# A change to a kernel

A Trainium2 kernel in raw Bass. Each change is traced through the code before it is run; then its result is given, and at the end why.

## The inputs

From the reference program:

~~~python
D_MODEL = 1024
BATCH = 1
SEQ = 1024
DEPTH = 1
N_META = 16
D_INNER = 2 * D_MODEL
D_ATTN = D_INNER // 4
D_CONV = D_INNER // 4
D_SSM = D_INNER // 2
ATTN_HEADS = 4
ATTN_QK_DIM = D_ATTN // (2 * ATTN_HEADS)
ATTN_V_DIM = 2 * ATTN_QK_DIM
SCONV_WIDTH = 3
SSM_HEAD_DIM = 64
SSM_HEADS = D_SSM // SSM_HEAD_DIM
SSM_GROUPS = 4
SSM_STATE = 128
SSM_CONV_WIDTH = 4
SSM_CONV_DIM = D_SSM + 2 * SSM_GROUPS * SSM_STATE
CHUNK = 128
N_PAD = CHUNK - N_META
NORM_EPS = 1e-5
MASK_VALUE = -1e30
IN_SPLIT_SIZES = (D_ATTN, D_ATTN, D_ATTN, D_ATTN,
                  D_CONV, D_CONV, D_CONV, D_CONV,
                  D_SSM, SSM_CONV_DIM, SSM_HEADS)
N_IN = sum(IN_SPLIT_SIZES)
IN_SPLIT_POINTS = tuple(int(s) for s in np.cumsum(IN_SPLIT_SIZES)[:-1])
kernel_name = "hybrid_diffattn_shortconv_ssd_meta"
_drawn_inputs = setup_inputs
def setup_inputs(seed: int = 0) -> dict:
    key = jax.random.key(seed)
    ks = jax.random.split(key, 16)
    nrm = jax.random.normal
    dt0 = jnp.exp(jax.random.uniform(ks[11], (DEPTH, SSM_HEADS), minval=math.log(1e-3), maxval=math.log(1e-1)))
    return {
        "x": nrm(ks[0], (BATCH, SEQ, D_MODEL), jnp.float32),
        "meta_tokens": nrm(ks[1], (N_META, D_MODEL), jnp.float32),
        "norm_w": 1.0 + 0.02 * nrm(ks[2], (DEPTH, D_MODEL), jnp.float32),
        "w_in": nrm(ks[3], (DEPTH, D_MODEL, N_IN), jnp.float32) * D_MODEL ** -0.5,
        "w_out": nrm(ks[4], (DEPTH, D_INNER, D_MODEL), jnp.float32) * D_INNER ** -0.5,
        "attn_lambda": 0.1 * nrm(ks[5], (DEPTH, 4, ATTN_QK_DIM), jnp.float32),
        "attn_norm_w": 1.0 + 0.02 * nrm(ks[6], (DEPTH, ATTN_V_DIM), jnp.float32),
        "sconv_w": nrm(ks[7], (DEPTH, SCONV_WIDTH, D_CONV), jnp.float32) * SCONV_WIDTH ** -0.5,
        "ssm_conv_w": nrm(ks[8], (DEPTH, SSM_CONV_WIDTH, SSM_CONV_DIM), jnp.float32) * SSM_CONV_WIDTH ** -0.5,
        "ssm_conv_b": 0.02 * nrm(ks[9], (DEPTH, SSM_CONV_DIM), jnp.float32),
        "ssm_a_log": jnp.log(jax.random.uniform(ks[10], (DEPTH, SSM_HEADS), minval=1.0, maxval=16.0)),
        "ssm_dt_bias": dt0 + jnp.log(-jnp.expm1(-dt0)),
        "ssm_d": 1.0 + 0.02 * nrm(ks[12], (DEPTH, SSM_HEADS), jnp.float32),
        "ssm_norm_w": 1.0 + 0.02 * nrm(ks[13], (DEPTH, D_SSM), jnp.float32),
        "final_norm_w": 1.0 + 0.02 * nrm(ks[14], (D_MODEL,), jnp.float32),
    }
def setup_inputs(seed=0):
    import zlib
    import numpy as np
    out = dict(_drawn_inputs(seed))
    spreads = {}
    factors = {'norm_w': 2.699,
     'attn_lambda': 23.9,
     'attn_norm_w': 64.0,
     'ssm_conv_b': 29.152,
     'ssm_d': 64.0,
     'ssm_norm_w': 39.976,
     'final_norm_w': 8.251}
    for name, (base, spread) in spreads.items():
        noise = np.random.default_rng([zlib.crc32(name.encode()), seed]).standard_normal(out[name].shape)
        drawn = base * np.exp(spread * noise) if base else spread * noise
        out[name] = __import__('jax').numpy.asarray(drawn.astype(out[name].dtype))
    for name, factor in factors.items():
        out[name] = (out[name] * factor).astype(out[name].dtype)
    return out
~~~

## The kernel

This version passes the check below. Parts that the changes do not touch are left out, as marked.

~~~python
import math
from contextlib import ExitStack
import numpy as np
import concourse.bass as bass
from concourse import mybir
F32 = mybir.dt.float32
F32R = mybir.dt.float32r
BF16 = mybir.dt.bfloat16
ALU = mybir.AluOpType
ACT = mybir.ActivationFunctionType
AX = mybir.AxisListType
P = 128
D = 1024
T = 1024
META = 16
L = META + T
PIECES = 3
PW = 348
LP = PIECES * PW
KD = D // P
N_IN = 7184
HEADS = 4
QK = 64
QB = T // P
CH = QB + 1
SH = 16
R = SH // HEADS
HD = 64
GW = R * HD
OB = 4
XT = D // P
KO = 2 * D // P
HALF = D // 2
EPS = 1e-5
LAM_INIT = 0.8 - 0.6 * math.exp(-0.3 * 0)
MASK = -1e30
O_TOP = 2.0 ** 64
C_Q, C_K, C_V, C_G, C_CB, C_CC, C_CH, C_GC = (512 * n for n in range(8))
C_Z, C_XS, C_B, C_C, C_DT = 4096, 5120, 6144, 6656, 7168
TILES = [(C_Q, P), (C_K, P), (C_V, P), (C_G, P), (C_XS, GW), (C_XS + P, GW), (C_B, P), (C_C, P),
         (C_Z, GW), (C_Z + P, GW), (C_CB, P), (C_CC, P), (C_CH, P), (C_GC, P)]
NT = len(TILES)
(TQ, TK, TV, TG, TXS0, TXS1, TB, TC, TZ0, TZ1, TCB, TCC, TCH, TGC) = range(NT)
PZ = TZ0 * PIECES
PPI = (NT - 2) * PIECES + QB
def first_piece(t):
    return t * PIECES if t <= TZ0 else PZ + QB + (t - TCB) * PIECES
def tile_of(p):
    return divmod(p, PIECES) if p < PZ else (TCB + (p - PZ - QB) // PIECES, (p - PZ - QB) % PIECES)
R_CW, R_CB, R_SW, R_SN, R_NW, R_AN, R_END = 0, 64, 80, 92, 100, 108, 109
def schedule(last):
    out = []
    def add(name, arg=0, d=0):
        if not (last and d):
            out.append((name, arg, d))
    def ahead(name, t, d):
        add(name, t % NT, d + t // NT)
    def half_pieces(tiles, d):
        units = []
        for t in tiles:
            for tc in range(PIECES):
                for h in range(2):
                    p = first_piece(t) + tc
                    u = []
                    if (tc, h) == (0, 0):
                        u += [("load", t + 2, d), ("split", t + 1, d)]
                        if t == TXS0:
                            u.append(("params", 0, d))
                    u.append(("project", (p, h), d))
                    if h == 1:
                        u.append(("piece", p, d))
                        if tc == PIECES - 1 and TXS0 <= t <= TC:
                            u.append(("taps", t, d))
                    if (tc, h) == (1, 0) and TXS0 < t <= TC:
                        u.append(("gate_taps", t - 1, d))
                    units.append(u)
        return units
    def filler(units, slots):
        state = [0, 0.0]
        def fill(weight=1.0):
            state[1] += weight
            while state[0] < len(units) and state[0] < len(units) * state[1] / slots - 1e-9:
                for name, arg, d in units[state[0]]:
                    if name in ("load", "split"):
                        ahead(name, arg, d)
                    else:
                        add(name, arg, d)
                state[0] += 1
        return fill
    fill = filler(half_pieces([TG, TXS0, TXS1, TB, TC], 0), sum(ATT_FILL))
    for s in range(QB + 1):
        f = ATT_FILL[s] / 3
        if s < QB:
            add("scores", (s, 0))
        if s == 0:
            add("turn_v")
        fill(f)
        if s >= 2:
            add("attn_out", s - 2)
        if s >= 1:
            add("turn", s - 1)
        if s < QB:
            add("exp", (s, 0))
        fill(f)
        if s < QB:
            add("scores", (s, 1))
            add("exp", (s, 1))
        if s >= 1 and s < QB:
            add("values", s - 1)
        if s < QB:
            add("mix", s)
        fill(f)
    add("gate_taps", TC)
    add("split", TZ1)
    add("load", TCB)
    add("load", TCC)
    add("z", 1)
    add("values", QB - 1)
    add("decay", 1)
    add("chunk", 0)
    add("z", 2)
    add("attn_out", QB - 1)
    add("store_attn")
    units = [[("z", a, 0)] for a in range(3, QB + 1)]
    units[-1].append(("split", TCB, 0))
    conv = half_pieces([TCB, TCC, TCH, TGC], 0)
    conv[-1].append(("conv", 0, 0))
    if last:
        for n in range(len(conv)):
            if ("split", TGC, 0) in conv[n]:
                conv[n].append(("out_load", 0, 0))
        conv[-1] += [("out_split", n, 0) for n in range(OB)]
        units += conv
    else:
        units += conv + half_pieces([TQ, TK, TV], 1)
    slots = LAST_FILL if last else SCAN_FILL
    fill = filler(units, sum(slots))
    for c in range(1, CH + 3):
        f = slots[c - 1] / 3
        if c < CH:
            add("chunk", c)
# ... lines 142 to 144 left out
        if c - 1 < CH:
            add("scan", c - 1)
            if 0 < c < CH - 1:
                add("carry", c)
        if c + 1 < CH:
            add("decay", c + 1)
        fill(f)
        if 1 <= c - 2 < CH:
            add("ssm_out", c - 2)
        fill(f)
    add("store_ssm")
    return out
ATT_FILL = (2, 2, 2, 2, 2, 2, 2, 2, 2)
SCAN_FILL = (1,) * 10 + (0,)
LAST_FILL = (1,) * 9 + (0, 0)
BODY = schedule(False)
LAST = schedule(True)
AHEAD = [("load", 0, 1), ("load", 1, 1), ("split", 0, 1)] + [s for s in BODY if s[2] == 1 and s[:2] not in (("load", 0), ("load", 1), ("split", 0))]
DVE_OWN = 82
class Chain:
    def __init__(self, sem, per):
        self.sem, self.per, self.base, self.n, self.before = sem, per, 0, 0, None
    def begin(self, i):
        if self.before is None:
            self.before = self.n
        self.base, self.n = self.before + i * self.per, 0
    def end(self):
        assert self.n == self.per, self.n
    def __call__(self, eng, ins):
        self.n += 1
        ins.then_inc(self.sem, 1)
        eng.wait_ge(self.sem, self.base + self.n)
def token_cols(c):
    return (0, META) if c == 0 else (META + P * (c - 1), META + P * c)
def build(nc, x, meta_tokens, norm_w, w_in, w_out, attn_lambda, attn_norm_w, sconv_w, ssm_conv_w,
# ... lines 180 to 184 left out
    with ExitStack() as ctx:
        def sb(name, shape, dt=F32):
            return ctx.enter_context(nc.sbuf_tensor(name, shape, dt))
        def sem(name):
            return ctx.enter_context(nc.semaphore(name))
# ... lines 190 to 196 left out
        taken = [0]
        def part(n):
            taken[0] += n
            return work[:, taken[0] - n:taken[0]]
# ... lines 201 to 216 left out
        y_hi = u_hi[:, :, :].rearrange("p k n -> p (k n)")[:, 0:OB * T].rearrange("p (b n) -> p b n", b=OB)
        y_lo = u_lo[:, :, :].rearrange("p k n -> p (k n)")[:, 0:OB * T].rearrange("p (b n) -> p b n", b=OB)
        wo_raw = w_raw[:, :, :, :].rearrange("p b k n -> p (b k n)").rearrange("p (b n) -> p b n", b=OB)
        wo_hi = w_hi[:, :, :, :].rearrange("p b k n -> p (b k n)").rearrange("p (b n) -> p b n", b=OB)
        wo_lo = w_lo[:, :, :, :].rearrange("p b k n -> p (b k n)").rearrange("p (b n) -> p b n", b=OB)
# ... lines 222 to 225 left out
        conv_b_s = sb("conv_b_s", [P, LP])
        conv_u = sb("conv_u", [P, 2 + LP])
        conv_g = sb("conv_g", [P, LP])
        conv_y = sb("conv_y", [P, T])
# ... lines 230 to 239 left out
        state = sb("state", [P, GW])
# ... lines 241 to 257 left out
        par_cw = sb("par_cw", [P, 4, 4])
        par_cb = sb("par_cb", [P, 4])
        par_cbh = sb("par_cbh", [P, 4])
        par_sw = sb("par_sw", [P, 3])
# ... lines 262 to 275 left out
        def few(n):
            used[0] += n
            return small[:, used[0] - n:used[0]]
# ... lines 279 to 297 left out
        ps = ctx.enter_context(nc.psum_tensor("ps", [P, 8, 512], F32))
# ... lines 299 to 344 left out
        bank_free = [sem("bank_free0"), sem("bank_free1")]
# ... lines 346 to 351 left out
        raw_free = sem("raw_free")
# ... lines 353 to 370 left out
        o_tr = sem("o_tr")
        attn_ok = sem("attn_ok")
        attn_st = sem("attn_st")
        convg_ok = sem("convg_ok")
        convg_st = sem("convg_st")
# ... lines 376 to 380 left out
        x_free = sem("x_free")
# ... lines 382 to 397 left out
        y_lo_ok = sem("y_lo_ok")
        wo_lo_ok = sem("wo_lo_ok")
        out_k = sem("out_k")
        x_res = sem("x_res")
        out_bank = sem("out_bank")
        h_ok = sem("h_ok")
# ... lines 404 to 418 left out
        def _(eng):
            def load_x(r):
                if r >= 2:
                    eng.wait_ge(x_tr, r - 1)
                if r == 0:
                    eng.dma_start(prob[0][0:META, 0:D], meta_tokens).then_inc(x_in[0], 16)
                else:
                    eng.dma_start(prob[r % 2][:, 0:D], x_rows[(r - 1) * P:r * P, :]).then_inc(x_in[r % 2], 16)
# ... lines 427 to 449 left out
            x_tiles = x_rows.rearrange("(t p) d -> p t d", p=P)
            def load_out(half, k, b):
                eng.dma_start(y_raw[:, b, :], y_dram[bass.ds(k * P, P), :]).then_inc(yw_in[b], 16)
                eng.dma_start(wo_raw[:, b, :], w_out_rows[bass.ds(k * P, P), half * HALF:(half + 1) * HALF]).then_inc(yw_in[b], 16)
            def iteration(i, steps):
                for step, a, d in steps:
                    it = i + d
                    if step == "load":
                        at, by = TILES[a]
                        eng.wait_ge(w_lo_ok, it * NT + a + 1)
                        eng.dma_start(w_raw[:, a % 2, :, :], w_in_t[:, :, bass.ds(it * by + at, P)]).then_inc(w_in_ok[a % 2], 16)
                    elif step == "store_attn":
                        eng.wait_ge(attn_ok, it * QB + QB + 1)
                        eng.dma_start(y_dram[bass.ds(it * P, P), :], gate[:, META:L]).then_inc(attn_st, 16)
                    elif step == "conv":
                        eng.wait_ge(convg_ok, it + 2)
                        eng.dma_start(y_dram[bass.ds(it * P + HEADS * P, P), :], conv_y[:, :]).then_inc(convg_st, 16)
                    elif step == "decay":
                        eng.wait_ge(seg_ok, it * QB + max(a - 2, 0) + 1)
                        eng.dma_start(acum_b[:, a % 2, :, :],
                                      acum_dram[bass.ds(it * R, R), a * P:(a + 1) * P].partition_broadcast(P)).then_inc(acum_in[a % 2], 16)
                    elif step == "store_ssm":
                        eng.wait_ge(ys_ok, it * QB + QB + 1)
                        for t in range(2):
                            eng.dma_start(y_dram[bass.ds(it * GW + (2 * HEADS + t) * P, P), :], ys[:, t, :]).then_inc(ssm_st, 16)
                    elif step == "out_load":
                        eng.wait_ge(attn_st, 16 * HEADS + 16)
                        eng.wait_ge(s_done, HEADS * 2 * QB + 1)
                        eng.wait_ge(v_tr, HEADS + 1)
                        eng.wait_ge(w_lo_ok, HEADS * NT + 2)
                        for b in range(OB):
                            load_out(0, b, b)
# ... lines 482 to 484 left out
            iteration(HEADS - 1, LAST)
            def load_group(half, g):
                for b in range(OB):
                    n = half * KO + OB * g + b
                    eng.wait_ge(y_lo_ok, n - OB + 2)
                    eng.wait_ge(wo_lo_ok, n - OB + 2)
                    load_out(half, OB * g + b, b)
            eng.wait_ge(convg_st, 16 * HEADS + 16)
            eng.wait_ge(ssm_st, 32 * HEADS + 16)
            eng.wait_ge(scan_done, HEADS * CH + 1)
            eng.wait_ge(g_ok, HEADS * QB + 1)
            eng.dma_start(w_fin, final_norm_w.partition_broadcast(P)).then_inc(x_res, 16)
            with eng.Fori(1, KO // OB) as g:
# ... lines 498 to 508 left out
        def _(eng):
# ... lines 510 to 523 left out
            eng.memset(m_half[:, :], -0.5).then_inc(consts, 1)
            eng.memset(u_hi[:, :, L:LP].bitcast(F32), 0.0).then_inc(consts, 1)
            eng.memset(u_lo[:, :, L:LP].bitcast(F32), 0.0).then_inc(consts, 1)
            eng.wait_ge(consts, 8)
            def power(n, to, of, rows_=P):
                return eng.tensor_tensor(to[0:rows_, n:n + 1], of[0:rows_, n:n + 1], m_half[0:rows_, :], ALU.pow)
            def x_power(r):
                eng.wait_ge(x_ms, r + 1)
                power(r % 2, rs, ms, META if r == 0 else P).then_inc(x_rs, 1)
            x_power(0)
            for r in range(CH):
# ... lines 535 to 538 left out
                eng.wait_ge(u_hi_ok, r + 1)
                eng.tensor_tensor(u_lo[:, :, a:b], src, u_hi[:, :, a:b].bitcast(F32), ALU.subtract).then_inc(u_lo_ok, 1)
            eng.wait_ge(w_hi_ok, 1)
            eng.tensor_tensor(wd_lo, wd_raw, wd_hi.bitcast(F32), ALU.subtract).then_inc(w_lo_ok, 1)
            def low_w(n, b):
                eng.wait_ge(yw_hi, n + 1)
                eng.tensor_tensor(wo_lo[:, b, :], wo_raw[:, b, :], wo_hi[:, b, :].bitcast(F32), ALU.subtract).then_inc(wo_lo_ok, 1)
            def iteration(i, steps):
                for step, a, d in steps:
                    it = i + d
                    if step == "split":
                        eng.wait_ge(w_hi_ok, it * NT + a + 2)
                        eng.tensor_tensor(w_lo[:, a % 2, :, :], w_raw[:, a % 2, :, :],
                                          w_hi[:, a % 2, :, :].bitcast(F32), ALU.subtract).then_inc(w_lo_ok, 1)
                    elif step == "attn_out":
                        eng.wait_ge(o_ms_ok, it * QB + a + 2)
                        power(0, o_rs, o_ms).then_inc(o_rs_ok, 1)
                    elif step == "chunk" and a < CH - 1:
                        n = META if a == 0 else P
                        eng.wait_ge(xdt_ok, it * CH + a + 1)
                        eng.wait_ge(scan_done, it * CH + max(a - 1, 0) + 1)
                        eng.tensor_tensor(xdd[0:n, a % 2, :].rearrange("p (r d) -> p r d", r=R),
                                          xdt[0:n, a % 2, :].rearrange("p (r d) -> p r d", r=R),
                                          sg[0:n, 2, a, :].unsqueeze(2).to_broadcast([n, R, HD]), ALU.mult).then_inc(xdd_ok, 1)
                    elif step == "carry":
                        eng.wait_ge(state_ok, it * (CH - 1) + a + 1)
                        eng.tensor_tensor(state_d[:, :].rearrange("p (r d) -> p r d", r=R),
                                          state[:, :].rearrange("p (r d) -> p r d", r=R),
                                          sg[:, 4, a, :].unsqueeze(2).to_broadcast([P, R, HD]), ALU.mult).then_inc(sd_ok, 1)
                    elif step == "norm":
                        eng.wait_ge(z_ms_ok, it * QB + a + 1)
                        power(a % 2, z_rs, z_ms).then_inc(z_rs_ok, 1)
                    elif step == "out_split":
                        low_w(a, a)
# ... lines 573 to 583 left out
        def _(eng):
            def x_square(r):
                n = META if r == 0 else P
                eng.wait_ge(x_in[r % 2], 16 * (r // 2 + 1))
                eng.wait_ge(x_ms, max(r - 1, 0))
                eng.wait_ge(x_sq, r)
                eng.activation(th_tile[0:n, 0:D], prob[r % 2][0:n, 0:D], ACT.Square,
                               accum_out=ss[0:n, r % 2:r % 2 + 1]).then_inc(x_sq, 1)
            x_square(0)
            for r in range(CH):
# ... lines 594 to 597 left out
                eng.wait_ge(u_prod, r + 1)
                eng.copy(u_hi[:, :, a:b], src).then_inc(u_hi_ok, 1)
            eng.wait_ge(lam_sum, 1)
            eng.activation(lam_s[:, 2:4], lam_s[:, 0:2], ACT.Exp).then_inc(lam_exp, 1)
# ... lines 602 to 612 left out
            def high(n, b):
                eng.wait_ge(yw_in[b], (n - b) * (32 // OB) + 32)
                eng.copy(y_hi[:, b, :], y_raw[:, b, :])
                eng.copy(wo_hi[:, b, :], wo_raw[:, b, :]).then_inc(yw_hi, 1)
# ... lines 617 to 741 left out
        def _(eng):
# ... lines 743 to 757 left out
            def x_mean(r):
                n = META if r == 0 else P
                eng.wait_ge(x_sq, r + 1)
                eng.tensor_scalar(ms[0:n, r % 2:r % 2 + 1], ss[0:n, r % 2:r % 2 + 1], 1.0 / D, EPS, ALU.mult, ALU.add).then_inc(x_ms, 1)
            def x_scale(r):
                n = META if r == 0 else P
                eng.wait_ge(x_rs, r + 1)
                eng.tensor_scalar(prob[r % 2][0:n, 0:D], prob[r % 2][0:n, 0:D], rs[0:n, r % 2:r % 2 + 1], None, ALU.mult).then_inc(x_n, 1)
# ... lines 766 to 819 left out
            eng.tensor_copy(dt_row[:, 4 * P:8 * P], ps[0:SH, 6, :])
            eng.tensor_copy(dt_row[:, 8 * P:9 * P], ps[0:SH, 7, 0:P]).then_inc(acum_row, 1)
            eng.wait_ge(stat_e, 1)
            own(eng, eng.tensor_scalar(stat[:, 2:4, :, :], stat[:, 2:4, :, :], 0.5, None, ALU.mult))
            eng.wait_ge(acum_st, 16)
            def low_y(n, b):
                eng.wait_ge(yw_hi, n + 1)
                eng.tensor_tensor(y_lo[:, b, :], y_raw[:, b, :], y_hi[:, b, :].bitcast(F32), ALU.subtract).then_inc(y_lo_ok, 1)
            def iteration(i, steps):
                for step, a, d in steps:
# ... lines 830 to 847 left out
                    elif step == "piece":
# ... lines 849 to 852 left out
                        if t == TK:
                            eng.wait_ge(piece_done, it * PPI + a + 2)
                            eng.wait_ge(s_done, it * 2 * QB + 1)
                            eng.tensor_copy(k_t[:, cols], src).then_inc(done, 1)
                        elif t == TG:
                            eng.wait_ge(attn_st, it * 16 + 16)
                            eng.wait_ge(th_ok, it * 6 + tc + 1)
                            eng.scalar_tensor_tensor(gate[:, cols], th_piece[:, a % 2, :], 1.0, src, ALU.add, ALU.mult).then_inc(done, 1)
                        elif t == TCH:
                            eng.wait_ge(piece_done, it * PPI + a + 2)
                            eng.wait_ge(bank_free[(a - PIECES) % 2], it * (PPI // 2) + (a - PIECES) // 2 + 2)
                            c2 = slice(2 + tc * PW, 2 + (tc + 1) * PW)
                            eng.tensor_tensor(conv_u[:, c2], src, conv_u[:, c2], ALU.mult).then_inc(done, 1)
                        elif t == TGC:
                            eng.wait_ge(th_ok, it * 6 + 3 + tc + 1)
                            eng.scalar_tensor_tensor(conv_g[:, cols], th_piece[:, a % 2, :], 1.0, src, ALU.add, ALU.mult).then_inc(done, 1)
                    elif step == "taps":
                        n = a - TXS0
                        dst = (xs[:, 0, :], xs[:, 1, :], b_t, c_t)[n]
                        src = raws[n % 2]
                        for b in range(2):
                            eng.wait_ge(bank_free[b], it * (PPI // 2) + (PIECES * (a + 1) + 1 - b) // 2 + 1)
                        own(eng, eng.tensor_scalar(dst, src[:, 0:LP], par_cw[:, 0, n:n + 1], par_cb[:, n:n + 1], ALU.mult, ALU.add))
                        for j in range(1, 4):
                            ins = eng.scalar_tensor_tensor(dst, src[:, j:j + LP], par_cw[:, j, n:n + 1], dst, ALU.mult, ALU.add)
                            if j < 3:
                                own(eng, ins)
                        ins.then_inc(raw_free, 1)
                    elif step == "gate_taps":
                        n = a - TXS0
                        dst = (xs[:, 0, :], xs[:, 1, :], b_t, c_t)[n]
                        eng.wait_ge(thc_ok, it * 4 + n + 1)
                        eng.scalar_tensor_tensor(dst, th_tile[:, :], 1.0, dst, ALU.add, ALU.mult).then_inc(conv_ok, 1)
                    elif step == "turn_v":
                        eng.wait_ge(v_tr, it + 2)
                        eng.tensor_copy(v_blk[:, 0:4, :], t_ps[0][:, :]).then_inc(v_blk_ok, 1)
                    elif step == "scores":
# ... lines 890 to 893 left out
                        if s > 0:
                            eng.wait_ge(exp_ok, n - 1 + 1)
                        eng.tensor_reduce(mx[:, m:m + 1], s_ps[:, 0:nk], AX.X, ALU.max, negate=True).then_inc(max_ok, 1)
                    elif step == "mix":
                        nk = P * (a + 1) + META
# ... lines 899 to 907 left out
                        eng.tensor_copy(a_t[:, 0:nb, :], t_ps[0][:, 0:nb * P]).then_inc(a_t_ok, 1)
                    elif step == "values":
                        b = a % 2
                        eng.wait_ge(o_done, it * QB + a + 1)
                        own(eng, eng.tensor_scalar(o_n, o_ps[:, P:2 * P], rinv[:, b, 0:1], O_TOP, ALU.mult, ALU.min))
                        eng.tensor_scalar(o_n, o_n, -O_TOP, O_TOP ** -0.5, ALU.max, ALU.mult).then_inc(o_c_ok, 1)
                    elif step == "attn_out":
                        n = it * QB + a
                        b = a % 2
                        eng.wait_ge(o_sq, n + 2)
                        own(eng, eng.tensor_scalar(o_fit[:, :], o_ss[:, :], O_TOP, None, ALU.is_lt))
                        eng.tensor_scalar(o_ms[:, :], o_ss[:, :], 1.0 / P, EPS / O_TOP, ALU.mult, ALU.add).then_inc(o_ms_ok, 1)
                        eng.wait_ge(o_rs_ok, n + 1)
                        eng.tensor_scalar(o_n, o_n, o_rs[:, 0:1], o_fit[:, 0:1], ALU.mult, ALU.mult).then_inc(o_n_ok, 1)
                        eng.wait_ge(o_tr, n + 1)
                        ca, cb = token_cols(a + 1)
                        eng.scalar_tensor_tensor(gate[:, ca:cb], o_ps[:, 2 * P:3 * P], a_norm[:, 0:1], gate[:, ca:cb],
                                                 ALU.mult, ALU.mult).then_inc(attn_ok, 1)
                    elif step == "conv":
                        eng.wait_ge(convg_st, it * 16 + 16)
                        own(eng, eng.tensor_scalar(conv_y[:, :], conv_u[:, META:META + T], par_sw[:, 0:1], None, ALU.mult))
                        for j in range(1, 3):
                            own(eng, eng.scalar_tensor_tensor(conv_y[:, :], conv_u[:, META + j:META + j + T], par_sw[:, j:j + 1],
                                                              conv_y[:, :], ALU.mult, ALU.add))
                        own(eng, eng.tensor_tensor(conv_y[:, :], conv_y[:, :], conv_b_s[:, META:L], ALU.mult))
                        eng.scalar_tensor_tensor(conv_y[:, :], conv_y[:, :], 0.5, conv_g[:, META:L], ALU.mult, ALU.mult).then_inc(convg_ok, 1)
                    elif step == "decay":
                        eng.wait_ge(acum_in[a % 2], it * 64 + 16 * ((a + 1) // 2))
                        eng.wait_ge(scan_done, it * CH + max(a - 1, 0) + 1)
                        for r in range(R):
                            ins = eng.tensor_scalar(lmat[:, a % 2, r, :], acum_b[:, a % 2, r, :], sg[:, 1, a, r:r + 1], 0.0,
                                                    ALU.subtract, ALU.min)
                        ins.then_inc(seg_ok, 1)
                    elif step == "chunk":
# ... lines 942 to 949 left out
                        if a > 0:
                            eng.tensor_tensor(xd[:, b, :].rearrange("p (r d) -> p r d", r=R), x3,
                                              dg[:, :].unsqueeze(2).to_broadcast([P, R, HD]), ALU.mult)
                            own(eng, eng.scalar_tensor_tensor(cbm[:, b, :], x_ps[b][:, 3 * P:4 * P], 0.25, tri[:, :], ALU.mult, ALU.mult))
                        eng.tensor_copy(b_n[0:n, b, :], x_ps[b][0:n, 2 * P:3 * P]).then_inc(x_free, 1)
                        if a > 0:
                            eng.wait_ge(l_ok, it * QB + a)
# ... lines 957 to 959 left out
                    elif step == "z":
# ... lines 961 to 964 left out
                        eng.scalar_tensor_tensor(z_n[:, a - 1, :], th_piece[:, p % 2, 0:GW], 1.0, pb[p % 2][:, 0:GW],
                                                 ALU.add, ALU.mult).then_inc(bank_free[p % 2], 1)
                    elif step == "scan":
                        b = a % 2
                        eng.wait_ge(scan_done, it * CH + a + 2)
                        if a == 0:
                            eng.tensor_copy(state[:, :], st_ps[:, 0:GW]).then_inc(state_ok, 1)
                        elif a < CH - 1:
                            eng.wait_ge(sd_ok, it * (CH - 2) + a)
                            eng.tensor_tensor(state[:, :], state_d[:, :], st_ps[:, 0:GW], ALU.add).then_inc(state_ok, 1)
                        if a > 0:
                            own(eng, eng.tensor_tensor(y_a[:, :].rearrange("p (r d) -> p r d", r=R),
# ... lines 977 to 997 left out
            def add_bank(half, t):
                eng.wait_ge(out_bank, half * QB + t + 1)
                h = h_res[:, t, half * HALF:(half + 1) * HALF]
                eng.tensor_tensor(h, ps[:, t, :], h, ALU.add).then_inc(h_ok, 1)
# ... lines 1002 to 1018 left out
            def finish(t):
                eng.wait_ge(f_rs_ok, t + 1)
                eng.scalar_tensor_tensor(h_res[:, t, HALF:D], h_res[:, t, HALF:D], f_rs[:, t:t + 1], w_fin[:, HALF:D], ALU.mult, ALU.mult).then_inc(f_ok, 1)
# ... lines 1022 to 1028 left out
        def _(eng):
            def turn(dst, src, n=P):
                return eng.transpose(dst, src, ident[0:n, 0:n])
            eng.wait_ge(consts, 8)
# ... lines 1033 to 1042 left out
            eng.wait_ge(lam_row, 1)
            eng.matmul(o_ps[:, 0:1], ones[0:1, :], lam_s[0:1, 5:6], start=True, stop=True).then_inc(lam_pe, 1)
            def project(dst, m, cols, wh, wl, ks=range(KD)):
                terms = [(wh, u_hi), (wh, u_lo), (wl, u_hi)]
                for k in ks:
                    for n, (w, u) in enumerate(terms):
                        ins = eng.matmul(dst, w[:, k, 0:m], u[:, k, cols], start=(k == 0 and n == 0), stop=(k == KD - 1 and n == 2))
                return ins
            eng.wait_ge(u_lo_ok, CH)
            eng.wait_ge(w_lo_ok, 1 + 1)
            for tc in range(PIECES):
                if tc == 2:
                    eng.wait_ge(lam_ok, 1)
                project(ps[0:SH, 5 + tc, 0:PW], SH, slice(tc * PW, (tc + 1) * PW), wd_hi, wd_lo).then_inc(dt_pe, 1)
            eng.wait_ge(dt_row_ok, 1)
            for c in range(CH):
# ... lines 1059 to 1061 left out
            eng.matmul(o_ps[:, 0:CH * SH], tri[:, :], sp[:, 4, :], start=True, stop=True)
            eng.matmul(o_ps[:, CH * SH:2 * CH * SH], ones[:, :], sp[:, 4, :], start=True, stop=True).then_inc(cum_pe, 1)
            eng.wait_ge(acum_ok, 1)
            eng.wait_ge(stat_x, 1)
            for c in range(CH):
                ins = turn(ps[0:SH, 5 + c // 4, (c % 4) * P:(c % 4 + 1) * P], stat[:, 1, c, :])
            ins.then_inc(acum_tr, 1)
            eng.wait_ge(acum_row, 1)
            def iteration(i, steps):
                for step, a, d in steps:
                    it = i + d
                    if step == "project":
                        p, h = a
                        t, tc = tile_of(p)
                        if (tc, h) == (0, 0):
                            eng.wait_ge(w_lo_ok, it * NT + t + 3)
                        if h == 0:
                            eng.wait_ge(bank_free[p % 2], it * (PPI // 2) + p // 2 + 1)
                        ins = project(pb[p % 2][:, 0:PW], P, slice(tc * PW, (tc + 1) * PW), w_hi[:, t % 2], w_lo[:, t % 2],
                                      range(h * KD // 2, (h + 1) * KD // 2))
                        if h == 1:
                            ins.then_inc(piece_done, 1)
                    elif step == "turn_v":
                        for b in range(2):
                            eng.wait_ge(bank_free[b], it * (PPI // 2) + (PIECES * (TV + 1) + 1 - b) // 2 + 1)
                        eng.wait_ge(ys_ok, it * QB + 1)
                        eng.wait_ge(state_ok, it * (CH - 1) + 1)
# ... lines 1089 to 1092 left out
                    elif step == "scores":
                        s, m = a
                        n = it * 2 * QB + 2 * s + m
                        if (s, m) == (0, 0):
                            for b in range(2):
                                eng.wait_ge(bank_free[b], it * (PPI // 2) + PIECES * (TK + 1) // 2 + 1)
                            eng.wait_ge(x_free, it * CH + 1)
                            eng.wait_ge(y_gated, it * QB + 1)
                        eng.wait_ge(exp_ok, n + 1)
                        qa, qb = token_cols(s + 1)
                        q = q_map[m][:, qa:qb]
                        for at in range(0, (s + 1) * P, 512):
# ... lines 1105 to 1107 left out
                            if last:
                                eng.matmul(s_ps[:, s * P:(s + 1) * P], ident_b[:, :], mask_b[:, :], start=False, stop=True)
                        eng.matmul(s_ps[:, (s + 1) * P:(s + 1) * P + META], q, k_t[:, 0:META], start=True, stop=True).then_inc(s_done, 1)
                    elif step == "turn":
                        eng.wait_ge(mix_ok, it * QB + a + 2)
# ... lines 1113 to 1121 left out
                    elif step == "values":
                        eng.wait_ge(a_t_ok, it * QB + a + 2)
                        eng.wait_ge(a_m_ok, it * QB + a + 2)
                        for n in range(a + 1):
                            eng.matmul(o_ps[:, P:2 * P], a_t[:, n, :], v_blk[:, n, :], start=(n == 0), stop=False)
                        eng.matmul(o_ps[:, P:2 * P], a_meta[:, :], v_meta, start=False, stop=True).then_inc(o_done, 1)
                    elif step == "attn_out":
                        eng.wait_ge(o_n_ok, it * QB + a + 1)
                        turn(o_ps[:, 2 * P:3 * P], o_n).then_inc(o_tr, 1)
                    elif step == "chunk":
                        n = META if a == 0 else P
# ... lines 1133 to 1137 left out
                        if a >= 2:
                            eng.wait_ge(x_free, it * CH + a - 1 + 1)
                        for t in range(2):
                            turn(x_ps[b][0:n, t * P:(t + 1) * P], xs[:, t, ca:cb])
# ... lines 1142 to 1145 left out
                    elif step == "z":
                        p = PZ + a - 1
                        ca, cb = token_cols(a)
                        if a == 1:
                            eng.wait_ge(w_lo_ok, it * NT + TZ1 + 2 + 1)
                        eng.wait_ge(bank_free[p % 2], it * (PPI // 2) + p // 2 + 1)
                        terms = [(u_hi, w_hi), (u_hi, w_lo), (u_lo, w_hi)]
                        for k in range(KD):
# ... lines 1154 to 1156 left out
                    elif step == "scan":
# ... lines 1158 to 1168 left out
                            ins = eng.matmul(y_ps[b][:, GW:2 * GW], c_t[:, ca:cb], state[:, :], start=True, stop=True)
                        if a < CH - 1:
                            eng.wait_ge(xdd_ok, it * (CH - 1) + a + 2)
                            eng.wait_ge(x_free, it * CH + a + 2)
                            ins = eng.matmul(st_ps[:, 0:GW], b_n[0:n, b, :], xdd[0:n, b, :], start=True, stop=True)
                        ins.then_inc(scan_done, 1)
                    elif step == "ssm_out":
                        eng.wait_ge(y_n_ok, it * QB + a)
                        eng.wait_ge(ys_ok, it * QB + a - 1 + 1)
                        turn(yt_ps[:, 0:P], y_n[:, a % 2, 0:P])
                        turn(yt_ps[:, P:2 * P], y_n[:, a % 2, P:2 * P]).then_inc(y_tr, 1)
            iteration(-1, AHEAD)
            with eng.Fori(0, HEADS - 1) as i:
                iteration(i, BODY)
            iteration(HEADS - 1, LAST)
            def multiply(n, b, t, first, last):
                terms = [(y_hi, wo_hi), (y_hi, wo_lo), (y_lo, wo_hi)]
                for m, (y, w) in enumerate(terms):
                    ins = eng.matmul(ps[:, t, :], y[:, b, t * P:(t + 1) * P], w[:, b, :], start=(first and m == 0),
                                     stop=(last and m == 2), skip_group_check=True)
                return ins
            def out_tile(n, b, half, first):
                eng.wait_ge(y_lo_ok, n + 2)
                eng.wait_ge(wo_lo_ok, n + 2)
                for t in range(QB):
                    if first and half == 1:
                        eng.wait_ge(h_ok, t + 1)
                    ins = multiply(n, b, t, first, False)
                ins.then_inc(out_k, 1)
            for b in range(2):
                eng.wait_ge(bank_free[b], HEADS * PPI // 2 + 1)
            eng.wait_ge(y_gated, HEADS * QB + 1)
            eng.wait_ge(ys_ok, HEADS * QB + 1)
            for half in range(2):
                for b in range(OB):
                    out_tile(half * KO + b, b, half, b == 0)
                with eng.Fori(1, KO // OB - 1) as g:
                    for b in range(OB):
                        out_tile(half * KO + OB * g + b, b, half, False)
                at = (half + 1) * KO - OB
                for b in range(OB - 2):
                    out_tile(at + b, b, half, False)
                eng.wait_ge(y_lo_ok, at + OB + 1)
                eng.wait_ge(wo_lo_ok, at + OB + 1)
                for t in range(QB):
                    for b in range(OB - 2, OB):
                        ins = multiply(at + b, b, t, False, b == OB - 1)
                    ins.then_inc(out_bank, 1)
_INS = ["x", "meta_tokens", "norm_w", "w_in", "w_out", "attn_lambda", "attn_norm_w", "sconv_w", "ssm_conv_w",
        "ssm_conv_b", "ssm_a_log", "ssm_dt_bias", "ssm_d", "ssm_norm_w", "final_norm_w"]
def kernel(**inputs):
# ... lines 1220 to 1223 left out
    for name in _INS:
        a = np.ascontiguousarray(inputs[name])
        arrays[f"in_{name}"] = a
        args.append(nc.dram_tensor(f"in_{name}", a.shape, mybir.dt.from_np(a.dtype), kind="ExternalInput").ap())
    args.append(nc.dram_tensor("out_0", (1, T, D), F32, kind="ExternalOutput").ap())
    args.append(nc.dram_tensor("y_scratch", (2 * D, T), F32, kind="Internal").ap())
    args.append(nc.dram_tensor("acum_scratch", (SH, CH * P), F32, kind="Internal").ap())
# ... lines 1231 to 1234 left out
~~~

## The check

Each version is built for the chip and then run in the instruction-level simulator with its race detector on. The run must end, and the outputs must be finite and agree with the reference within bounds. A version can fail by a data race, a semaphore race, a deadlock, NaN or inf, wrong values, a read of memory that it has not written, or a refusal by the build. The simulator fills memory that was never written with NaN and refuses most reads of bytes that still belong to an earlier tile.

## Change 1, to the kernel above

~~~diff
--- before.py
+++ after.py
@@ -56,83 +56,94 @@
     def ahead(name, t, d):
         add(name, t % NT, d + t // NT)
     def half_pieces(tiles, d):
-        units = []
+        units = [[] for _ in range(len(tiles) * PIECES * 2)]
+        tail = [[] for _ in range(6)]
+        places = units + tail
+        n = 0
         for t in tiles:
+            units[n] += [("load", t + 2, d), ("split", t + 1, d)]
+            if t == TXS0:
+                units[n].append(("params", 0, d))
             for tc in range(PIECES):
-                for h in range(2):
-                    p = first_piece(t) + tc
-                    u = []
-                    if (tc, h) == (0, 0):
-                        u += [("load", t + 2, d), ("split", t + 1, d)]
-                        if t == TXS0:
-                            u.append(("params", 0, d))
-                    u.append(("project", (p, h), d))
-                    if h == 1:
-                        u.append(("piece", p, d))
-                        if tc == PIECES - 1 and TXS0 <= t <= TC:
-                            u.append(("taps", t, d))
-                    if (tc, h) == (1, 0) and TXS0 < t <= TC:
-                        u.append(("gate_taps", t - 1, d))
-                    units.append(u)
-        return units
+                p = first_piece(t) + tc
+                units[n].append(("project", (p, 0), d))
+                units[n + 1] += [("project", (p, 1), d), ("piece", p, d)]
+                n += 2
+            if TXS0 <= t <= TC:
+                for tap in range(4):
+                    places[n - 1 + tap].append(("taps", (t, tap), d))
+                places[n + 3].append(("gate_taps", t, d))
+            if t == TGC:
+                for part in range(5):
+                    places[n - 1 + part].append(("conv", part, d))
+        return units, tail
     def filler(units, slots):
         state = [0, 0.0]
         def fill(weight=1.0):
             state[1] += weight
             while state[0] < len(units) and state[0] < len(units) * state[1] / slots - 1e-9:
-                for name, arg, d in units[state[0]]:
-                    if name in ("load", "split"):
-                        ahead(name, arg, d)
-                    else:
-                        add(name, arg, d)
+                emit(units[state[0]])
                 state[0] += 1
         return fill
-    fill = filler(half_pieces([TG, TXS0, TXS1, TB, TC], 0), sum(ATT_FILL))
+    def emit(unit):
+        for name, arg, d in unit:
+            if name in ("load", "split"):
+                ahead(name, arg, d)
+            else:
+                add(name, arg, d)
+    units, tail = half_pieces([TG, TXS0, TXS1, TB, TC], 0)
+    units[-1] += [("split", TZ1, 0), ("load", TCB, 0), ("load", TCC, 0)]
+    fill = filler(units, sum(ATT_FILL))
     for s in range(QB + 1):
         f = ATT_FILL[s] / 3
         if s < QB:
             add("scores", (s, 0))
         if s == 0:
             add("turn_v")
-        fill(f)
         if s >= 2:
             add("attn_out", s - 2)
+        fill(f)
         if s >= 1:
             add("turn", s - 1)
         if s < QB:
             add("exp", (s, 0))
+        if s == QB:
+            emit(tail[0])
+            emit(tail[1])
+            add("z", 1)
         fill(f)
         if s < QB:
             add("scores", (s, 1))
             add("exp", (s, 1))
-        if s >= 1 and s < QB:
+        if s >= 1:
             add("values", s - 1)
         if s < QB:
             add("mix", s)
+        if s >= 1:
+            add("o_norm", s - 1)
         fill(f)
-    add("gate_taps", TC)
-    add("split", TZ1)
-    add("load", TCB)
-    add("load", TCC)
-    add("z", 1)
-    add("values", QB - 1)
-    add("decay", 1)
+    add("z", 2)
+    emit(tail[2])
+    emit(tail[3])
+    add("z", 3)
     add("chunk", 0)
-    add("z", 2)
     add("attn_out", QB - 1)
     add("store_attn")
-    units = [[("z", a, 0)] for a in range(3, QB + 1)]
+    add("decay", 1)
+    units = [[("z", a, 0)] for a in range(4, QB + 1)]
     units[-1].append(("split", TCB, 0))
-    conv = half_pieces([TCB, TCC, TCH, TGC], 0)
-    conv[-1].append(("conv", 0, 0))
+    conv, tail = half_pieces([TCB, TCC, TCH, TGC], 0)
     if last:
         for n in range(len(conv)):
             if ("split", TGC, 0) in conv[n]:
                 conv[n].append(("out_load", 0, 0))
-        conv[-1] += [("out_split", n, 0) for n in range(OB)]
         units += conv
     else:
-        units += conv + half_pieces([TQ, TK, TV], 1)
+        more = half_pieces([TQ, TK, TV], 1)[0]
+        for n, unit in enumerate(tail):
+            more[n] += unit
+        tail = []
+        units += conv + more
     slots = LAST_FILL if last else SCAN_FILL
     fill = filler(units, sum(slots))
     for c in range(1, CH + 3):
@@ -148,13 +159,22 @@
                 add("carry", c)
         if c + 1 < CH:
             add("decay", c + 1)
+        if c == CH and last:
+            for unit in tail:
+                emit(unit)
+            add("out_split", 0)
+            add("out_split", 1)
+            add("out_begin")
         fill(f)
         if 1 <= c - 2 < CH:
             add("ssm_out", c - 2)
         fill(f)
     add("store_ssm")
+    if last:
+        add("out_split", 2)
+        add("out_split", 3)
     return out
-ATT_FILL = (2, 2, 2, 2, 2, 2, 2, 2, 2)
+ATT_FILL = (2, 2, 2, 2, 2, 2, 2, 2, 0)
 SCAN_FILL = (1,) * 10 + (0,)
 LAST_FILL = (1,) * 9 + (0, 0)
 BODY = schedule(False)
@@ -461,7 +481,7 @@
                     elif step == "store_attn":
                         eng.wait_ge(attn_ok, it * QB + QB + 1)
                         eng.dma_start(y_dram[bass.ds(it * P, P), :], gate[:, META:L]).then_inc(attn_st, 16)
-                    elif step == "conv":
+                    elif step == "conv" and a == 4:
                         eng.wait_ge(convg_ok, it + 2)
                         eng.dma_start(y_dram[bass.ds(it * P + HEADS * P, P), :], conv_y[:, :]).then_inc(convg_st, 16)
                     elif step == "decay":
@@ -550,7 +570,7 @@
                         eng.wait_ge(w_hi_ok, it * NT + a + 2)
                         eng.tensor_tensor(w_lo[:, a % 2, :, :], w_raw[:, a % 2, :, :],
                                           w_hi[:, a % 2, :, :].bitcast(F32), ALU.subtract).then_inc(w_lo_ok, 1)
-                    elif step == "attn_out":
+                    elif step == "o_norm":
                         eng.wait_ge(o_ms_ok, it * QB + a + 2)
                         power(0, o_rs, o_ms).then_inc(o_rs_ok, 1)
                     elif step == "chunk" and a < CH - 1:
@@ -867,17 +887,20 @@
                             eng.wait_ge(th_ok, it * 6 + 3 + tc + 1)
                             eng.scalar_tensor_tensor(conv_g[:, cols], th_piece[:, a % 2, :], 1.0, src, ALU.add, ALU.mult).then_inc(done, 1)
                     elif step == "taps":
-                        n = a - TXS0
+                        t, j = a
+                        n = t - TXS0
                         dst = (xs[:, 0, :], xs[:, 1, :], b_t, c_t)[n]
                         src = raws[n % 2]
-                        for b in range(2):
-                            eng.wait_ge(bank_free[b], it * (PPI // 2) + (PIECES * (a + 1) + 1 - b) // 2 + 1)
-                        own(eng, eng.tensor_scalar(dst, src[:, 0:LP], par_cw[:, 0, n:n + 1], par_cb[:, n:n + 1], ALU.mult, ALU.add))
-                        for j in range(1, 4):
+                        if j == 0:
+                            for b in range(2):
+                                eng.wait_ge(bank_free[b], it * (PPI // 2) + (PIECES * (t + 1) + 1 - b) // 2 + 1)
+                            own(eng, eng.tensor_scalar(dst, src[:, 0:LP], par_cw[:, 0, n:n + 1], par_cb[:, n:n + 1], ALU.mult, ALU.add))
+                        else:
                             ins = eng.scalar_tensor_tensor(dst, src[:, j:j + LP], par_cw[:, j, n:n + 1], dst, ALU.mult, ALU.add)
                             if j < 3:
                                 own(eng, ins)
-                        ins.then_inc(raw_free, 1)
+                            else:
+                                ins.then_inc(raw_free, 1)
                     elif step == "gate_taps":
                         n = a - TXS0
                         dst = (xs[:, 0, :], xs[:, 1, :], b_t, c_t)[n]
@@ -911,26 +934,29 @@
                         eng.wait_ge(o_done, it * QB + a + 1)
                         own(eng, eng.tensor_scalar(o_n, o_ps[:, P:2 * P], rinv[:, b, 0:1], O_TOP, ALU.mult, ALU.min))
                         eng.tensor_scalar(o_n, o_n, -O_TOP, O_TOP ** -0.5, ALU.max, ALU.mult).then_inc(o_c_ok, 1)
-                    elif step == "attn_out":
+                    elif step == "o_norm":
                         n = it * QB + a
-                        b = a % 2
                         eng.wait_ge(o_sq, n + 2)
                         own(eng, eng.tensor_scalar(o_fit[:, :], o_ss[:, :], O_TOP, None, ALU.is_lt))
                         eng.tensor_scalar(o_ms[:, :], o_ss[:, :], 1.0 / P, EPS / O_TOP, ALU.mult, ALU.add).then_inc(o_ms_ok, 1)
                         eng.wait_ge(o_rs_ok, n + 1)
                         eng.tensor_scalar(o_n, o_n, o_rs[:, 0:1], o_fit[:, 0:1], ALU.mult, ALU.mult).then_inc(o_n_ok, 1)
-                        eng.wait_ge(o_tr, n + 1)
+                    elif step == "attn_out":
+                        eng.wait_ge(o_tr, it * QB + a + 1)
                         ca, cb = token_cols(a + 1)
                         eng.scalar_tensor_tensor(gate[:, ca:cb], o_ps[:, 2 * P:3 * P], a_norm[:, 0:1], gate[:, ca:cb],
                                                  ALU.mult, ALU.mult).then_inc(attn_ok, 1)
                     elif step == "conv":
-                        eng.wait_ge(convg_st, it * 16 + 16)
-                        own(eng, eng.tensor_scalar(conv_y[:, :], conv_u[:, META:META + T], par_sw[:, 0:1], None, ALU.mult))
-                        for j in range(1, 3):
-                            own(eng, eng.scalar_tensor_tensor(conv_y[:, :], conv_u[:, META + j:META + j + T], par_sw[:, j:j + 1],
+                        if a == 0:
+                            eng.wait_ge(convg_st, it * 16 + 16)
+                            own(eng, eng.tensor_scalar(conv_y[:, :], conv_u[:, META:META + T], par_sw[:, 0:1], None, ALU.mult))
+                        elif a < 3:
+                            own(eng, eng.scalar_tensor_tensor(conv_y[:, :], conv_u[:, META + a:META + a + T], par_sw[:, a:a + 1],
                                                               conv_y[:, :], ALU.mult, ALU.add))
-                        own(eng, eng.tensor_tensor(conv_y[:, :], conv_y[:, :], conv_b_s[:, META:L], ALU.mult))
-                        eng.scalar_tensor_tensor(conv_y[:, :], conv_y[:, :], 0.5, conv_g[:, META:L], ALU.mult, ALU.mult).then_inc(convg_ok, 1)
+                        elif a == 3:
+                            own(eng, eng.tensor_tensor(conv_y[:, :], conv_y[:, :], conv_b_s[:, META:L], ALU.mult))
+                        else:
+                            eng.scalar_tensor_tensor(conv_y[:, :], conv_y[:, :], 0.5, conv_g[:, META:L], ALU.mult, ALU.mult).then_inc(convg_ok, 1)
                     elif step == "decay":
                         eng.wait_ge(acum_in[a % 2], it * 64 + 16 * ((a + 1) // 2))
                         eng.wait_ge(scan_done, it * CH + max(a - 1, 0) + 1)
@@ -1067,6 +1093,21 @@
                 ins = turn(ps[0:SH, 5 + c // 4, (c % 4) * P:(c % 4 + 1) * P], stat[:, 1, c, :])
             ins.then_inc(acum_tr, 1)
             eng.wait_ge(acum_row, 1)
+            def multiply(n, b, t, first, last):
+                terms = [(y_hi, wo_hi), (y_hi, wo_lo), (y_lo, wo_hi)]
+                for m, (y, w) in enumerate(terms):
+                    ins = eng.matmul(ps[:, t, :], y[:, b, t * P:(t + 1) * P], w[:, b, :], start=(first and m == 0),
+                                     stop=(last and m == 2), skip_group_check=True)
+                return ins
+            def out_tile(n, b, half, first, banks=range(QB)):
+                eng.wait_ge(y_lo_ok, n + 2)
+                eng.wait_ge(wo_lo_ok, n + 2)
+                for t in banks:
+                    if first and half == 1:
+                        eng.wait_ge(h_ok, t + 1)
+                    ins = multiply(n, b, t, first, False)
+                if banks[-1] == QB - 1:
+                    ins.then_inc(out_k, 1)
             def iteration(i, steps):
                 for step, a, d in steps:
                     it = i + d
@@ -1172,6 +1213,12 @@
                             eng.wait_ge(x_free, it * CH + a + 2)
                             ins = eng.matmul(st_ps[:, 0:GW], b_n[0:n, b, :], xdd[0:n, b, :], start=True, stop=True)
                         ins.then_inc(scan_done, 1)
+                    elif step == "out_begin":
+                        for b in range(2):
+                            eng.wait_ge(bank_free[b], HEADS * PPI // 2 + 1)
+                        eng.wait_ge(x_free, HEADS * CH + 1)
+                        for b in range(2):
+                            out_tile(b, b, 0, b == 0, range(QB // 2))
                     elif step == "ssm_out":
                         eng.wait_ge(y_n_ok, it * QB + a)
                         eng.wait_ge(ys_ok, it * QB + a - 1 + 1)
@@ -1181,27 +1228,11 @@
             with eng.Fori(0, HEADS - 1) as i:
                 iteration(i, BODY)
             iteration(HEADS - 1, LAST)
-            def multiply(n, b, t, first, last):
-                terms = [(y_hi, wo_hi), (y_hi, wo_lo), (y_lo, wo_hi)]
-                for m, (y, w) in enumerate(terms):
-                    ins = eng.matmul(ps[:, t, :], y[:, b, t * P:(t + 1) * P], w[:, b, :], start=(first and m == 0),
-                                     stop=(last and m == 2), skip_group_check=True)
-                return ins
-            def out_tile(n, b, half, first):
-                eng.wait_ge(y_lo_ok, n + 2)
-                eng.wait_ge(wo_lo_ok, n + 2)
-                for t in range(QB):
-                    if first and half == 1:
-                        eng.wait_ge(h_ok, t + 1)
-                    ins = multiply(n, b, t, first, False)
-                ins.then_inc(out_k, 1)
-            for b in range(2):
-                eng.wait_ge(bank_free[b], HEADS * PPI // 2 + 1)
             eng.wait_ge(y_gated, HEADS * QB + 1)
             eng.wait_ge(ys_ok, HEADS * QB + 1)
             for half in range(2):
                 for b in range(OB):
-                    out_tile(half * KO + b, b, half, b == 0)
+                    out_tile(half * KO + b, b, half, b == 0, range(QB // 2 if half == 0 and b < 2 else 0, QB))
                 with eng.Fori(1, KO // OB - 1) as g:
                     for b in range(OB):
                         out_tile(half * KO + OB * g + b, b, half, False)
~~~

### Trace

1. The hunks, in order.
   - `half_pieces` now returns `units, tail`. Taps are split over 4 places, `gate_taps` comes at `n + 3`, and `conv` is split into 5 parts from TGC's last unit into `tail`.
   - The attention loop: `attn_out` before `fill`, `values(7)` and `z 1` inside s=8, new `o_norm`, and `ATT_FILL` ends in 0.
   - The scan loop: at `c == CH and last` it emits the tail, `out_split` 0 and 1, and `out_begin`. `out_split` 2 and 3 come after `store_ssm`.
   - Sync: the conv store happens at `a == 4`.
   - GpSimd: the power moves to `o_norm`.
   - Vector: `taps`, `o_norm`, `attn_out` and `conv` are split.
   - Tensor: `multiply` and `out_tile` move up. `out_begin` writes ps banks 0..3, and the later `out_tile` calls skip those banks for b<2 in half 0.

2. Attention filler. There are 5 tiles × 6 = 30 units and 16 slots. Steps s=0..7 give 24 fills of 2/3, which total 16, so all 30 units are out before s=8. For TC (n=30), taps 0 is in units[29], taps 1, 2 and 3 are in tail[0..2], and the gate is in tail[3]. `emit(tail[0])` to `emit(tail[3])` all precede `chunk 0`. For an inner tile, `gate_taps` lies in the next tile's fourth unit, ahead of that tile's own taps. That order holds.

3. Does the own count still match `DVE_OWN = 82`? Taps have 3 per tile before and after (j=0,1,2). Conv has 4 (parts 0 to 3). The `o_fit` line moves from `attn_out` to `o_norm`, once each for a=0..7. The total is unchanged.

4. `o_n` is a single buffer. Can `values(s-1)` overwrite it before the transpose of `s-2` has read it? Vector `attn_out(s-2)` comes earlier in the same s and has `eng.wait_ge(o_tr, it * QB + a + 1)`. For s=8 that is attn_out(6) before values(7). For a new head, attn_out(7) has already waited. No overwrite is possible.

5. The `o_ps` bank: can PE `values(s-1)` write while Vector reads columns 2P:3P in `attn_out(s-2)`? PE waits for `a_t_ok`, which Vector increments in `turn(s-1)`, after that read in its strict FIFO. The transpose of `attn_out(a)` waits for `o_n_ok`, incremented after Vector's `values(a)` read. Both are ordered. Scalar's producer of `o_sq` stands in lines left out (iteration partly left out), so nothing is claimed about it.

6. The early weight steps: `split TZ1`, `load TCB` and `load TCC` follow TC's final project and piece in units[29]. `load` waits for `w_lo_ok` of the tile two before it: TCB on TZ0's split, TCC on TZ1's. The order split 8, split 9, load 10, load 11 can be satisfied.

7. Body filler. The conv tail has entries conv 1..4 for `places[n-1+part]`, with n=24: conv 0 is in units[23] of conv, and conv 1..4 are in tail[0..3]. In BODY these go to `more[0..3]`, directly after conv's last unit. Conv 0 precedes conv 1 there, and the sync store at part 4 follows its `convg_ok`. The non-last heads are consistent.

8. LAST filler. Units are z 4..8 = 5, plus conv 24, which makes 29. `LAST_FILL = (1,) * 9 + (0, 0)` sums to 9, with `f = slots[c - 1] / 3`. Is everything emitted before c=9 reaches `out_begin`? The context shows two `fill(f)` calls after that point in each c. Lines 142 to 144 are left out. By the divisor 3 they can hold the remaining fill, beside the `norm` step that GpSimd handles.
   - Through c=8 the weight is 8. With a third fill in c=9 it is 8.333.
   - 29 × 8.333 / 9 = 26.85, so units 0..26 are out, 27 in number.
   - Units 27 and 28 are emitted by the two fills after `out_begin`.
   - Unit 27 is `project` (43, 0). Unit 28 is `project` (43, 1), `piece` 43 and `conv` 0, since `first_piece(TGC)` = 24+8+9 = 41 and tc=2 gives 43.

9. What does PE's `out_begin` need? It has `eng.wait_ge(bank_free[b], HEADS * PPI // 2 + 1)`. PPI = 12·3+8 = 44, so the value is 89. The counting rule: turn_v waits (9+1-b)//2+1, which is 5 for b=1 after pieces 0..8, whose odd members number 4. So bank_free[1] starts at 1 and rises by one per odd piece. It reaches 1 + 4·22 = 89 only after piece 43 of head 3 is released. That release is Vector's `.then_inc(done, 1)` for TGC, which needs piece 43's project. Could another increment fill in? Pieces of a further head are not in LAST, where only `units += conv` runs, so there is none. The count just before piece 43 is 88.

10. PE stops at 89 with 88, and the project that would supply the missing one lies behind it in PE's own program order. The Trainium skill (TensorE) states that only LDWEIGHTS is pulled ahead and that matmuls stay in program order; a later matmul cannot pass a waiting sequencer. The circle is PE `out_begin` → Vector `piece` 43 → PE `project` 43. No timing avoids it.

11. The same displacement affects Vector: in LAST, tail conv 1..4 come before conv 0. The wait `eng.wait_ge(convg_st, it * 16 + 16)` sits in part 0 only, so conv 1 of head 3 writes `conv_y` without that wait for head 2's store DMA. Vector reaches this after scan 8, and the result would use head 2's stale `conv_y`. In time, head 2's store DMA was issued several steps earlier.

12. The remaining new access: `out_begin` banks 0..3. It waits for both pb banks and `x_free` at its full count. Banks 4..7 keep the later waits for `y_gated` and `ys_ok`. `out_k` is still incremented once per tile, through `banks[-1] == QB - 1`. The exact aliases are in lines left out.

13. Weighing. The PE circle at `out_begin` holds on every schedule and ends the run. The order of conv 1 before conv 0 is a real second fault. The forecast is a hang in the last head's scan loop at c=9.

Verdict before the run: it deadlocks (chance of passing: 4 in 100).

### Result

The version deadlocked.

~~~text
DeadlockException: Deadlock detected!
simulate(): machine quiescent with 14 timeline(s) still parked — deadlock:
  Core 0: ACT waits for PE, PE waits for DVE, DVE waits for ACT.
  The program has branches, so an instruction said to be still to come may never run.
  Core 0: ACT is stuck at I-1926 (EventSemaphore, just before kernel.py:635): piece_done (Sem138) is 176 and must be >= 177. PE I-7472 (Matmult, kernel.py:1075) would add 1, but comes 53 instructions after I-7416, where PE is stuck.
  Core 0: PE is stuck at I-7416 (EventSemaphore, just before kernel.py:1099): bank_free1 (S
~~~

## Trying a fix

Steps 8 to 10 hold: ACT's 176 against 177 is piece 43; PE's `bank_free1` line, whose counts are cut, is `out_begin`. A repair must emit every filler unit before `c == CH`; shortening `LAST_FILL` does, also curing step 11 and `out_split` overwriting `u_hi` before that project.

~~~diff
--- before.py
+++ after.py
@@ -177,5 +177,5 @@
 ATT_FILL = (2, 2, 2, 2, 2, 2, 2, 2, 0)
 SCAN_FILL = (1,) * 10 + (0,)
-LAST_FILL = (1,) * 9 + (0, 0)
+LAST_FILL = (1,) * 8 + (0, 0, 0)
 BODY = schedule(False)
 LAST = schedule(True)
~~~

Three thirds for each of c=1 to 8 now emit all 29 units, so project 43, its piece and conv 0 precede the tail, `out_split` and `out_begin`; both bank counts can reach 89. `BODY` already packs 47 units into ten slots, a denser order than 29 in eight. Eleven entries remain for `slots[c - 1]`. The risk left is the aliases of banks 0 to 3, which stand in left-out lines and which the stall could have hidden. Chance of passing: 83 in 100.

The patched version passed the check.

The run confirms the new order; it was not run on a chip. The patch cures the stall and keeps `out_begin` and the early `out_split`. It spreads the ninth entry's filler over the first eight, and the order now rests on `LAST_FILL` alone. The try's "`out_split` overwriting `u_hi` before that project" guessed at ACT's left-out branch and is false: line 635 is `high`'s `y_hi` copy, and ACT was held before it. "Three thirds" rests on the left-out `fill`. The "must" is too strong: placing the tail, `out_split` and `out_begin` after the last `fill` that emits a unit would also put piece 43 first.

## Why change 1 failed

A wait must not precede, on its own engine, the work that leads to its increment. The rule comes from the code and the message.

Before the change PE's bank waits followed `iteration(HEADS - 1, LAST)`, and `out_split` followed the last `project` and `piece` in `conv[-1]`. Every engine therefore met piece 43 first.

The same waits on a chip would hang as well (not run).

The trace in hindsight. The forecast of a deadlock was right. Steps 8 to 10 decided it: 27 units out, and `project` 43 on PE behind PE's own wait.

Step 10's circle holds as a dependency, since `piece` 43 needs `project` 43, but it leaves out ACT, which the message puts between DVE and PE. By the diff's offsets, ACT's line 635 is the copy into `y_hi` in `high`, so ACT stands in `out_split`. Vector's `out_split` also precedes piece 43, so DVE likely waits for `yw_hi` in `low_y`; its branch is left out.

Step 8 inferred a third fill from left-out lines. Step 5 placed the `a_t_ok` copy under `turn`, a branch whose head is not printed.

Step 11's second fault stands in the printed order: tail `conv` 1 to 4 before `conv` 0, the only part with the `convg_st` wait. The message reports no race, so whether the checker would flag it is not shown. The patched version does not have it, since the tail now follows `conv` 0.

To carry over. When a step that waits for a full semaphore count is inserted into a schedule shared by all engines, list which units are still unemitted there. Check that none of them, on the waiting engine, leads to the last increment.
